# Conditioned hybrid block: recurrent heads, top-k attention and routed experts

A Trainium2 kernel in Tile, and a series of changes to it. Each change is traced through the code, then its result is given.

The kernel modulates the normalized input and projects it piece by piece on the PE, with float32 operands split into high and low float32r parts. Python generators for the indexer, the gated recurrent heads, the attention heads and the remaining modulation rows are interleaved with these pieces by `pump` and `drain`, which use the estimated engine times kept in `Pace`. Under `tc.manual_schedule()` each engine takes its instructions in the order in which the generators issue them. A generator yields the names that must be in `done` before it is resumed, and these names keep the few slots of each tile tag passing on in an order that can finish. After the output projection, tokens are gathered for each expert, the expert weights stream through the reused buffers in `spots`, and `further` handles experts with more than 128 tokens.

## The inputs

The reference program's inputs, by name, type and shape:

~~~text
x: float32 [1, 512, 1024]
c: float32 [1, 1024]
w_ada: float32 [1, 1024, 6144]
b_ada: float32 [1, 6144]
norm1_g: float32 [1, 1024]
norm2_g: float32 [1, 1024]
w_in: float32 [1, 1024, 4168]
lb_logits: float32 [2, 512]
rec_out_g: float32 [1, 512]
q_norm_g: float32 [1, 64]
k_norm_g: float32 [1, 64]
idx_k_norm_g: float32 [1, 64]
idx_k_norm_b: float32 [1, 64]
attn_out_g: float32 [1, 512]
rel_bias: float32 [32, 8]
w_out: float32 [1, 1024, 1024]
w_rg: float32 [1, 1024, 4]
b_rg: float32 [1, 4]
w_re: float32 [1, 1024, 16]
b_re: float32 [1, 16]
w1: float32 [1, 16, 1024, 512]
w3: float32 [1, 16, 1024, 512]
w2: float32 [1, 16, 512, 1024]
~~~

## The kernel

This version passes the check below. Parts that the changes do not touch are left out, as marked.

~~~python
from contextlib import ExitStack
import numpy as np
import concourse.bass as bass
import concourse.tile as tile
from concourse import mybir
from concourse._compat import with_exitstack
F32 = mybir.dt.float32
F32R = mybir.dt.float32r
BF16 = mybir.dt.bfloat16
I32 = mybir.dt.int32
U32 = mybir.dt.uint32
AF = mybir.ActivationFunctionType
OP = mybir.AluOpType
PSUM = bass.MemoryType.PSUM
DRAM = bass.MemoryType.DRAM
T, D, P = 512, 1024, 128
KT = D // P
EPS = 1e-6
BIG = 1e30
MARK = -3e38
LOW = -1e38
AHEAD, WPB, RING, DDB, MWB = 2, 3, 4, 5, 12
TMP = {"nl": 3, "pt": 4, "sq": 2, "zs": 2}
TAIL = "r0 r1 k0 q0 v0 r2 k1 q1 v1 r3 k2 q2 v2 k3 q3 v3"
YACT = True
PUMP = 8
HSTAG = 0
MARGIN = 0
REC_FIRST = False
TOPK_REST = 1400
OUT_ORDER = list(range(8)) if REC_FIRST else [4, 5, 6, 7, 0, 1, 2, 3]
IK_PIECE, IQ0, RF0, RQ0, RI0, RG0, AQ0, AK0, AV0 = 0, 1, 5, 9, 13, 17, 21, 25, 29
CST = {}
_off = 0
for _n, _w in (("ident", 128), ("tri", 128), ("tok", 4), ("slot", 128), ("desc", 16),
               ("bo64", 128), ("hmask", 448), ("sel2", 128)):
    CST[_n] = (_off, _off + _w)
    _off += _w
CST_W, CSM_W = CST["desc"][1], _off - CST["desc"][1]
VEC = {}
_off = 0
for _n, _w in (("c", 8), ("sc1b", 8), ("sh1b", 8), ("n1g", 8), ("lb0", 4), ("lb1", 4), ("recg", 4),
               ("qg", 1), ("kg", 1), ("ikg", 1), ("ikb", 1), ("attg", 4)):
    VEC[_n] = (_off, _off + _w)
    _off += _w
VEC_W = _off
DBG = {}
LOG = []
class Pace:
    RATE = {"pe": 0.417, "act": 0.84, "dve": 1.04, "pool": 1.95}
    def __init__(self):
        self.free = dict.fromkeys(("pe", "act", "dve", "pool", "dma"), 0.0)
        self.at = 0.0
        self.banks = []
    def engine(self, eng, name):
        return Paced(self, eng, name)
    def issue(self, name, n, passes=1):
        t = max(self.free[name], self.at) + 60 + n * passes * self.RATE[name]
        if name == "pe":
            t -= 60
        self.free[name] = t
        self.at = max(self.at, t)
    def move(self, size=1.0):
        t = max(self.free["dma"], self.at) + 1460 * size
        self.free["dma"] = t
        return t + 2000
class Paced:
    def __init__(self, pace, eng, name):
        self.pace, self.eng, self.name = pace, eng, name
    def __getattr__(self, op):
# ... lines 71 to 73 left out
        def call(*a, **k):
            r = f(*a, **k)
            o = k["out"] if "out" in k else a[0]
            n = int(np.prod(o.shape[1:]))
            if op in ("max", "activation"):
                n = int(np.prod(a[1].shape[1:])) + 260 * ("accum_out" in k)
            passes = 1
            if self.name == "pe":
                n = max(n, P)
                passes = 2 if op == "transpose" else (4 if a[1].dtype == F32 else 1) * o.shape[0] / P
            self.pace.issue(self.name, n, passes)
            return r
        return call
@with_exitstack
def hymba_kernel(ctx, tc, x, w_ada, w_in, w_out, w_r, w1, w3, w2, vec, rows, n2g, rb, rel, cst, t5, out):
    nc = tc.nc
    pace = Pace()
    sp = nc.sync
    act, dve, pool, pe = (pace.engine(e, n) for e, n in (
        (nc.scalar, "act"), (nc.vector, "dve"), (nc.gpsimd, "pool"), (nc.tensor, "pe")))
    ctx.enter_context(tc.manual_schedule())
    def dbg(name, ap):
        if name in DBG:
            sp.dma_start(DBG[name], ap)
    cp = ctx.enter_context(tc.tile_pool(name="cp", bufs=1))
    dp = ctx.enter_context(tc.tile_pool(name="dp", bufs=1, space=DRAM))
    wp = ctx.enter_context(tc.tile_pool(name="wp", bufs=WPB))
    ar = ctx.enter_context(tc.tile_pool(name="ar", bufs=1))
    mp = ctx.enter_context(tc.tile_pool(name="mp", bufs=1))
    mixer = ctx.enter_context(ExitStack())
    ps = mixer.enter_context(tc.tile_pool(name="ps", bufs=2, space=PSUM))
    def place4(tag, shape, dtype, name):
        return ar.tile(shape, dtype, tag=tag, name=name)
    def ring(name="raw"):
        return ar.tile([P, D], F32, tag="raw", name=name, bufs=RING)
    def bank(shape=None, tag="a", bufs=4):
        t = ps.tile(shape or [P, 512], F32, tag=tag, name=tag, bufs=bufs)
        if tag == "a":
            pace.banks.append(None)
            if len(pace.banks) > bufs:
                pace.at = max(pace.at, pace.banks[-1 - bufs] or 0.0)
        return t
    class Side:
        def __init__(self, gen, name):
            self.gen, self.name, self.ready, self.need = gen, name, pace.at, ()
    active, done = [], {}
    def spawn(gen, name=None, first=False):
        s = Side(gen, name)
        active.insert(0, s) if first else active.append(s)
    def eligible(s):
        if all(n in done for n in s.need):
            return max([s.ready] + [done[n] for n in s.need])
        return None
    def resume(s, t):
        keep, pace.at = pace.at, t
        try:
            s.need = next(s.gen) or ()
            s.ready = pace.at
        except StopIteration:
            active.remove(s)
            done[s.name] = pace.at
        for i in range(max(0, len(pace.banks) - 4), len(pace.banks)):
            if pace.banks[i] is None:
                pace.banks[i] = pace.at
        pace.at = keep
    def mark(name):
        done[name] = pace.at
    def pump():
        light = 0
        while light < PUMP:
            now = pace.free["pe"]
            if len(pace.banks) >= 4 and pace.banks[-4] > now:
                return
            for s in active:
                t = eligible(s)
                if t is not None and t + MARGIN <= now:
                    light += s.name[0] == "level"
                    resume(s, t)
                    break
            else:
                return
    def drain(*names):
        while active if not names else not all(n in done for n in names):
            t, _, s = min((t, i, s) for i, s in enumerate(active) for t in [eligible(s)] if t is not None)
            resume(s, t)
        if names:
            pace.free["pe"] = max(pace.free["pe"], *(done[n] for n in names))
    act.preload_act_table_set("natural_log_exp_and_others")
    cs = cp.tile([P, CST_W], F32, name="cs")
    vc = cp.tile([P, VEC_W], F32, name="vc")
    act.dma_start(vc, vec)
    act.dma_start(cs[:, 0:P], cst[:, 0:P])
    def C(n):
        a, b = CST[n]
        return cs[:, a:b] if b <= CST_W else csm[:, a - CST_W:b - CST_W]
    def V(n, j=None):
        a, b = VEC[n]
        return vc[:, a:b] if j is None else vc[:, a + j:a + j + 1]
    ident = C("ident")
    eps = cp.tile([P, 1], F32, name="eps")
    dve.memset(eps, EPS)
    ones = cp.tile([P, P], F32, name="ones")
    dve.memset(ones, 1.0)
    modD = dp.tile([8, 512], F32, name="modD")
    lineD = dp.tile([8, 640], F32, name="lineD")
    lineR = dp.tile([8, P, 640], F32, name="lineR")
    tabD = dp.tile([16, P, 12], F32, name="tabD")
    h2D = dp.tile([T, D], F32, name="h2D")
    def tmp(tag, name, shape=None, dtype=F32):
        return mp.tile(shape or [P, T], dtype, tag=tag, name=name, bufs=TMP[tag])
    def rstd_of(dst, src, scale):
        act.activation(dst, src, AF.Ln, bias=eps[0:dst.shape[0]], scale=scale)
        act.activation(dst, dst, AF.Exp, scale=-0.5)
    pair = [None] * KT
    fresh = lambda kt, name, dtype=F32: place4(f"B{kt}", [P, 2, T], dtype, name)
    def set_mix(kt, v):
        if DBG.get("mixT") is not None:
            sp.dma_start(DBG["mixT"][:, kt], v)
        pair[kt] = fresh(kt, "mix", F32R)
        act.copy(pair[kt][:, 0], v)
        dve.tensor_tensor(pair[kt][:, 1], v, pair[kt][:, 0].bitcast(F32), op=OP.subtract)
    cT = cp.tile([P, 8], F32, name="cT")
# ... lines 196 to 199 left out
    cB = cp.tile([P, 8, 32], F32, name="cB")
    dve.tensor_copy(cB, cT[:, :, None].to_broadcast([P, 8, 32]))
    def ada_mm(raw, bk, j, k):
        for hf in range(2):
            g = 2 * j + hf
            pe.matmul(bk[32 * g:32 * g + 32], cB[:, k], raw[:, hf * 512:hf * 512 + 512],
                      start=k == 0, stop=k == KT - 1)
    order = [IK_PIECE] + [IQ0 + j for j in range(4)]
    for h in range(4):
        order += [RF0 + h, RQ0 + h, RG0 + h]
    for s in TAIL.split():
        order.append({"k": AK0, "q": AQ0, "v": AV0, "r": RI0}[s[0]] + int(s[1]))
    NZ = len(order)
    stream = [w_in[i] for i in order] + [w_out[i] for i in OUT_ORDER]
    raws, ready = {}, {}
    def fetch(n):
        if n < len(stream) and n not in raws:
            t = ring()
            sp.dma_start(t, stream[n])
            raws[n] = t, pace.move()
    def split(n):
# ... lines 221 to 228 left out
        wh = wp.tile([P, D], F32R, tag="wh", name="wh")
        wl = wp.tile([P, D], F32R, tag="wl", name="wl")
# ... lines 231 to 235 left out
    g1b = mp.tile([P, D], F32, tag="g1b", name="g1b")
    ssq = cp.tile([P, 4], F32, name="ssq")
    gs1 = cp.tile([P, 2, 4], F32, name="gs1")
    sh1 = cp.tile([P, 2, 4], F32, name="sh1")
    hx = []
    with tc.tile_pool(name="hd", bufs=1) as hd:
        xnT = hd.tile([P, KT, T], F32, name="xnT")
        xt, ra = [], []
        for t in range(4):
            xt.append(hd.tile([P, D], F32, name="xt", bufs=4))
# ... lines 246 to 254 left out
        relb = hd.tile([32, 8], F32, name="relb")
        act.dma_start(relb, rel)
        t5s = hd.tile([32, 640], F32, name="t5s")
# ... lines 258 to 262 left out
        for t in range(4):
            xn.append(hd.tile([P, D], F32, name="xn", bufs=4))
# ... lines 265 to 272 left out
        line = hd.tile([8, 640], F32, name="line")
# ... lines 274 to 282 left out
        asb = hd.tile([P, 512], F32, name="asb")
# ... lines 284 to 286 left out
        for b in range(4):
            pe.matmul(at[:, b, 0:4], asb[:, b * P:(b + 1) * P], ident[:, 0:P:32], start=True, stop=True)
        V24 = lambda n: V(n).rearrange("p (j b) -> p j b", j=2)
        atv = at[:, :, 0:4].rearrange("p b j -> p j b")
        dve.tensor_tensor(gs1, atv[:, 0:2], V24("sc1b"), op=OP.add)
        dve.scalar_tensor_tensor(gs1, gs1, 1.0, V24("n1g"), op0=OP.add, op1=OP.mult)
        dve.tensor_tensor(sh1, atv[:, 2:4], V24("sh1b"), op=OP.add)
        for k in range(KT):
            hx.append(place4(f"A{k}", [P, 2, T], F32R, "hx"))
            j, b = divmod(k, 4)
            act.activation(hx[k][:, 0], xnT[:, k], AF.Identity, bias=sh1[:, j, b:b + 1], scale=gs1[:, j, b:b + 1])
            (pool if k % 2 else dve).tensor_scalar(xnT[:, k], xnT[:, k], gs1[:, j, b:b + 1], sh1[:, j, b:b + 1],
                                                   op0=OP.mult, op1=OP.add)
            if k:
# ... lines 301 to 303 left out
        for j in range(4):
            pool.dma_start(lineR[2 * j:2 * j + 2], lineD[2 * j:2 * j + 2, None, :].to_broadcast([2, P, 640]))
    pace.banks.clear()
    def mm3(o, ah, al, bh, bl, start, stop):
        pe.matmul(o, ah, bh, start=start, stop=False)
        pe.matmul(o, ah, bl, start=False, stop=False)
        pe.matmul(o, al, bh, start=False, stop=stop)
# ... lines 311 to 327 left out
    def turn(kind, n):
        i = counts.get(kind, 0)
        counts[kind] = i + 1
        return (kind, i), [(kind, i - n)] if i >= n else ()
    gp = mixer.enter_context(ExitStack())
    heads = gp.enter_context(tc.tile_pool(name="heads", bufs=1))
    csm = heads.tile([P, CSM_W], F32, name="csm")
# ... lines 335 to 337 left out
    on128 = heads.tile([P, P], F32, name="on128")
    dve.memset(on128, 1.0 / 128)
    on64 = heads.tile([P, P], F32, name="on64")
    dve.memset(on64, 1.0 / 64)
    identb = heads.tile([P, P], BF16, name="identb")
    dve.tensor_copy(identb, ident)
    scanm = heads.tile([P, T], F32, name="scanm")
    dve.memset(scanm, 1.0)
    dve.memset(scanm.rearrange("p (s c) -> p s c", s=4)[:, :, 0:1], 0.0)
    keys = lambda name, shape=None, dtype=F32R: heads.tile(shape or [P, 2, T], dtype, tag="kk", name=name, bufs=2)
    ikT = keys("ikT")
    iwT = heads.tile([P, 4, 8], F32, name="iwT")
    negm = heads.tile([P, 1280], BF16, name="negm")
    NB = [128 * (b + 1) for b in range(4)]
    NOFF = [0, 128, 384, 768]
    dve.memset(negm[:, 0:128], 0.0)
    dve.memset(negm[0:64, 64:128], BIG)
    def ik_gen(z, zn):
        zs = tmp("zs", "zs")
        act.copy(zs, z)
        mark(zn)
        yield
        mu = bank()
# ... lines 361 to 379 left out
    score = [None, heads.tile([P, 256], F32, name="score1"), scores[:, 0:384], scores[:, 512:1024]]
    def iq_gen(j, z, zn):
        iqT = pair[4 + j] = fresh(4 + j, "iq", F32R)
        act.copy(iqT[:, 0], z)
        dve.tensor_tensor(iqT[:, 1], z, iqT[:, 0].bitcast(F32), op=OP.subtract)
        mark(zn)
        yield ["ik"] + ([f"iq{j - 1}"] if j else [])
        for b in range(1, 4):
            n = NB[b]
# ... lines 389 to 393 left out
            for i in range(2):
# ... lines 395 to 397 left out
                if j == 0 and i == 0:
                    dve.tensor_scalar(score[b], r[:, :n], w, None, op0=OP.mult)
                else:
                    dve.scalar_tensor_tensor(score[b], r[:, :n], w, score[b], op0=OP.mult, op1=OP.add)
            yield
    m8 = heads.tile([P, 3, 8], F32, name="m8")
# ... lines 404 to 417 left out
    lbc = cp.tile([P, 2, 4], F32, name="lbc")
    lbm = cp.tile([P, 4], F32, name="lbm")
# ... lines 420 to 427 left out
    qgn = cp.tile([P, 1], F32, name="qgn")
    dve.tensor_scalar(qgn, V("qg"), -0.125, None, op0=OP.mult)
    def work(name, shape=None, bufs=2):
        return heads.tile(shape or [P, T], F32, tag=name, name=name, bufs=bufs)
    atn = [work(f"atn{i}", [P, 4, P], 1) for i in range(2)]
    for a in atn:
        pool.memset(a, 0.0)
    fT, vR = [None] * 4, [None] * 4
    def sigmoid(z):
        s = tmp("nl", "sg")
        act.activation(s, z, AF.Sigmoid)
        return s
    def rf_gen(h, z, zn):
        s = sigmoid(z)
        mark(zn)
        fT[h] = work("f", bufs=4)
        dve.tensor_scalar(fT[h], s, lbc[:, 1, h:h + 1], lbc[:, 0, h:h + 1], op0=OP.mult, op1=OP.add)
        yield
    def rq_gen(h, z, zn):
        s = sigmoid(z)
        pair[h] = fresh(h, "qg")
        dve.tensor_tensor(pair[h][:, 0], z, s, op=OP.mult)
        mark(zn)
        yield
    def rg_gen(h, z, zn):
        s = sigmoid(z)
        dve.scalar_tensor_tensor(pair[h][:, 1], z, V("recg", h), s, op0=OP.mult, op1=OP.mult)
        mark(zn)
        yield
    def value_gen(z, zn, put, need2=()):
        me, need = turn("zs", TMP["zs"])
        zs = tmp("zs", "zs")
        act.copy(zs, z)
        mark(zn)
        yield need2
        pv = bank([P, 4, P])
        for t in range(4):
            pe.transpose(pv[:, t], zs[:, t * P:(t + 1) * P], ident)
        put(pv)
        mark(me)
    def ri_gen(h, z, zn):
        def put(pv):
            vR[h] = work("v", [P, 4, P])
            act.copy(vR[h], pv)
        return value_gen(z, zn, put, [("hgrn", h - 2)] if h > 1 else ())
    def level_gen(l, k, q, qf, b, an):
        m = 1 << l
        if l == 0:
            lt, rt = k, qf.rearrange("p (s c) -> p s c", s=4)
        else:
            me, need = turn("dd", DDB)
            yield need
            dd = work("dd", bufs=DDB)
            bv = b.rearrange("p (n c) -> p n c", c=2 * m)
            dv = dd.rearrange("p (n c) -> p n c", c=2 * m)
            kv = k.rearrange("p (n c) -> p n c", c=2 * m)
            qv = q.rearrange("p (n c) -> p n c", c=2 * m)
            pool.tensor_tensor(dv, bv, bv[:, :, m - 1:m].to_broadcast([P, T // (2 * m), 2 * m]), op=OP.subtract)
            act.activation(dv[:, :, 0:m], dv[:, :, 0:m], AF.Exp, scale=-1.0)
            act.activation(dv[:, :, m:], dv[:, :, m:], AF.Exp)
            dve.tensor_tensor(dv[:, :, 0:m], dv[:, :, 0:m], kv[:, :, 0:m], op=OP.mult)
            dve.tensor_tensor(dv[:, :, m:], dv[:, :, m:], qv[:, :, m:], op=OP.mult)
            yield
            lt = dd
            rt = dd.rearrange("p (s n c) -> p s n c", s=4, c=2 * m)[:, :, :, m:]
        pg = bank([P, 4, 64])
        for t in range(4):
            pe.matmul(pg[:, t], lt[:, t * P:(t + 1) * P], rt[:, t], start=True, stop=True)
        n = 64 // m
        ov = an.rearrange("p s (n c) -> p s n c", c=2 * m)[:, :, :, m:]
        gv = pg.rearrange("p s (n c) -> p s n c", c=m)
        mv = hmask[:, 64 * l:64 * l + 64].rearrange("p (n c) -> p n c", c=m)
        dve.copy_predicated(ov, mv[:, None].to_broadcast([P, 4, n, m]), gv)
        if l:
            mark(me)
        yield
    def hgrn_gen(h):
        yield [("f", i) for i in range(4)] + [("q", i) for i in range(4)] + [("g", i) for i in range(4)] + (
            [("hgrn", h - 2)] if h > 1 else ["ada1"]) + [("level", h - 1, l) for l in range(7) if h and HSTAG]
        f, q, g = fT[h], pair[h][:, 0], pair[h][:, 1]
        b = work("b")
        lf = work("eb")
        act.activation(lf, f, AF.Ln)
        qf = work("qf", [P, T // 2])
        dve.tensor_tensor(qf, q[:, 1::2], f[:, 1::2], op=OP.mult)
        k = f
# ... lines 514 to 517 left out
        for l in range(7):
            spawn(level_gen(l, k, q, qf, b, an), ("level", h, l))
        me, need = turn("dd", DDB)
        yield need
        dd = work("dd", bufs=DDB)
        bv = b.rearrange("p (s c) -> p s c", s=4)
        dv = dd.rearrange("p (s c) -> p s c", s=4)
        pool.tensor_tensor(dv[:, 0:3], bv[:, 0:3], bv[:, 0:3, 127:128].to_broadcast([P, 3, P]), op=OP.subtract)
        act.activation(dv[:, 0:3], dv[:, 0:3], AF.Exp, scale=-1.0)
        dve.tensor_tensor(dd[:, :384], dd[:, :384], k[:, :384], op=OP.mult)
        yield
        pk = bank([P, 4, P])
        for t in range(3):
            pe.transpose(pk[:, t], dd[:, t * P:(t + 1) * P], ident)
        keT = work("keT", [P, 3, P])
        act.copy(keT, pk[:, 0:3])
        mark(me)
# ... lines 535 to 538 left out
        dve.copy_predicated(an, idm[:, None, :].to_broadcast([P, 4, P]), pg)
        eb = work("eb")
        act.activation(eb, b, AF.Exp)
        yield [("v_r", h)]
        v = vR[h]
        pS = bank([P, 4, P])
        for t in range(3):
            pe.matmul(pS[:, t], keT[:, t], v[:, t], start=True, stop=True)
        S = work("S", [P, 3, P])
        dve.tensor_copy(S[:, 0], pS[:, 0])
        for t in (1, 2):
            dve.scalar_tensor_tensor(S[:, t], S[:, t - 1], eb[:, t * P + 127:t * P + 128], pS[:, t],
                                     op0=OP.mult, op1=OP.add)
        dve.tensor_tensor(eb[:, P:], q[:, P:], eb[:, P:], op=OP.mult)
        yield [("level", h, l) for l in range(7)] + [("o", h - 1) if h else "ada0"]
        po = bank(tag="o", bufs=1)
        for t in range(4):
            tt = slice(t * P, (t + 1) * P)
            pe.matmul(po[:, tt], v[:, t], an[:, t], start=True, stop=t == 0)
            if t:
                pe.matmul(po[:, tt], S[:, t - 1], eb[:, tt], start=False, stop=True)
        me, need = turn("sq", TMP["sq"])
        yield need
        sq = tmp("sq", "sq")
        act.activation(sq, po, AF.Square)
        yield
        ms = bank()
# ... lines 566 to 568 left out
        mark(("o", h))
        pool.tensor_tensor(sq, sq, g, op=OP.mult)
        set_mix(h, sq)
        mark(me)
    kT = [None] * 4
    def qk_gen(j, lst, g, z, zn):
        if lst is kT:
            yield [("att", j - 2)] if j > 1 else ["iq3"] if j == 0 else ["topk"]
        me, need = turn("sq", TMP["sq"])
        yield need
# ... lines 579 to 584 left out
        dve.scalar_tensor_tensor(sq, z, g, sq, op0=OP.mult, op1=OP.mult)
        mark(zn)
        lst[j] = keys("k") if lst is kT else fresh(4 + j, "q", F32R)
        act.copy(lst[j][:, 0], sq)
        dve.tensor_tensor(lst[j][:, 1], sq, lst[j][:, 0].bitcast(F32), op=OP.subtract)
        mark(me)
    qT = [None] * 4
    vT = [None] * 4
    def av_gen(j, z, zn):
        def put(pv):
            vT[j] = work("vv", [P, 4, P])
            act.copy(vT[j], pv)
        return value_gen(z, zn, put)
    def unit_gen(j, b, i, u, Wb, den, nmx, PT, pts):
        n = NB[b]
        r = slice(64 * i, 64 * i + 64)
# ... lines 601 to 605 left out
        nl = tmp("nl", "nl")
        dve.tensor_tensor_reduce(nl[:, :n], pl[:, :n], Wb[:, i, 384 - P * b:512], 1.0, 3e38,
                                 OP.add, OP.min, nmx[:, b, i:i + 1])
        act.activation(nl[:, :n], nl[:, :n], AF.Exp, scale=-1.0, bias=nmx[:, b, i:i + 1],
                       accum_out=den[:, b, i:i + 1])
        me, need = turn("pt", TMP["pt"])
# ... lines 612 to 616 left out
        PT[b, i] = tmp("pt", "PT")
        (act.copy if i else dve.tensor_copy)(PT[b, i][:, :n], pt[:, 0:b + 1].rearrange("p a b -> p (a b)"))
        mark(("nl", j, b, i))
        if i:
            yield [("unit", j, b, 0)]
            for kc in range(b + 1):
                for s in range(2):
                    pe.matmul(u[64 * s:64 * s + 64, b * P:(b + 1) * P], vT[j][:, kc, 64 * s:64 * s + 64],
                              PT[b, s][:, kc * P:(kc + 1) * P], start=kc == 0, stop=kc == b)
            mark(pts[b, 0])
            mark(pts[b, 1])
    units = []
    def attend_gen(j):
        yield [("bias", j - 1) if j else "ada1"]
        Wb = work("Wb", [P, 2, T], 1)
        pool.dma_start(Wb, bass.AP(tensor=lineR.tensor, offset=lineR.offset + 127 + 2 * j * P * 640,
                                   ap=[[639, P], [P * 640, 2], [1, T]]))
        yield [("ak", j), ("aq", j), ("av", j), "topk", *([("u", j - 1)] if j else ())]
        den = work("den", [P, 4, 2])
        nmx = work("nmx", [P, 4, 2])
        u = bank(tag="u", bufs=1)
        PT, pts = {}, {}
        for b in range(4):
            for i in range(2):
                if len(units) >= TMP["nl"]:
                    yield [("nl",) + units[-TMP["nl"]]]
                units.append((j, b, i))
                spawn(unit_gen(j, b, i, u, Wb, den, nmx, PT, pts), ("unit", j, b, i))
        yield [("nl", j, 3, 1)]
        mark(("bias", j))
        yield [("unit", j, b, i) for b in range(4) for i in range(2)]
        me, need = turn("sq", TMP["sq"])
        yield need
        pd = bank([P, 4, P])
        for b in range(4):
            pe.transpose(pd[0:2, b], den[:, b], ident)
        d2 = work("d2", [2, T], 1)
        act.activation(d2, pd[0:2].rearrange("p a b -> p (a b)"), AF.Square, scale=EPS ** 0.5)
        sq = tmp("sq", "sq")
        act.activation(sq, u, AF.Square)
        yield
        ms = bank()
        pe.matmul(ms, C("bo64"), sq, start=True, stop=False)
        pe.matmul(ms, C("sel2")[0:2], d2, start=False, stop=True)
        act.activation(sq, ms, AF.Ln)
        act.activation(sq, sq, AF.Exp, scale=-0.5)
        dve.scalar_tensor_tensor(sq, u, V("attg", j), sq, op0=OP.mult, op1=OP.mult)
        mark(("u", j))
        set_mix(4 + j, sq)
        mark(me)
    def ada_gen(i, parts, tag, after):
        yield after
        cols = [p * D + hf * 512 for p in parts for hf in range(2)]
        items = [(g, k) for g in range(4) for k in range(KT)]
        got = {}
        def load(n):
            if n < len(items):
                g, k = items[n]
                got[n] = work("dd", bufs=DDB), pace.move(0.5)
                sp.dma_start(got[n][0], w_ada[k * P:(k + 1) * P, cols[g]:cols[g] + 512])
        for n in range(DDB):
            load(n)
        bk = bank(tag=tag, bufs=1)
        both = work("Wb", [P, 2, T], 1)
        bs = tmp("pt", "bs")
        dve.memset(bs, 0.0)
        pool.dma_start(bs[0:P:32], rows[4 * i:4 * i + 4, :])
        for n, (g, k) in enumerate(items):
            t, at = got.pop(n)
            pace.at = max(pace.at, at)
            yield
            if k == 0:
                acc = both[:, g % 2]
                pool.tensor_scalar(acc, t, cT[:, 0:1], 0.0, op0=OP.mult, op1=OP.add)
            else:
                pool.tensor_scalar(t, t, cT[:, k:k + 1], 0.0, op0=OP.mult, op1=OP.add)
                pool.tensor_tensor(acc, acc, t, op=OP.add)
            load(n + DDB)
            if k == KT - 1:
                pace.at += 3000
                yield
                pe.matmul(bk[32 * g:32 * g + 32], ones[:, 0:32], acc, start=True, stop=True)
        yield
        dve.tensor_tensor(bs, bk, bs, op=OP.add)
        pool.dma_start(modD[4 * i:4 * i + 4], bs[0:P:32])
        if i == 0:
            mod_rows(g1b, 0)
    def mod_rows(dst, r):
        pool.dma_start(dst, bass.AP(tensor=modD.tensor, offset=modD.offset + r * 512, ap=[[0, P], [1, D]]))
    spawn(topk_gen(), "topk")
    spawn(ada_gen(0, (2, 3), "o", ["ik"]), "ada0")
    spawn(ada_gen(1, (4, 5), "u", ["ada0"]), "ada1")
    kinds = [(IK_PIECE, lambda j, *z: ik_gen(*z), lambda j: "ik"), (IQ0, iq_gen, lambda j: f"iq{j}"),
             (RF0, rf_gen, lambda j: ("f", j)), (RQ0, rq_gen, lambda j: ("q", j)),
             (RI0, ri_gen, lambda j: ("v_r", j)), (RG0, rg_gen, lambda j: ("g", j)),
             (AQ0, lambda j, *z: qk_gen(j, qT, qgn, *z), lambda j: ("aq", j)),
             (AK0, lambda j, *z: qk_gen(j, kT, V("kg"), *z), lambda j: ("ak", j)),
             (AV0, av_gen, lambda j: ("av", j))]
    for n, i in enumerate(order):
        z = zpiece(n)
        base, gen, name = max((k for k in kinds if k[0] <= i), key=lambda k: k[0])
        j = i - base
        spawn(gen(j, z, ("z", n)), name(j), first=True)
        if i == RG0 + 3:
            drain(*[(c, j) for c in "fqg" for j in range(4)])
            nc.scalar.preload_act_table_set("natural_log_exp_and_others")
            for h in range(4):
                spawn(hgrn_gen(h), ("hgrn", h))
        if base == AV0:
            spawn(attend_gen(j), ("att", j))
    xm = [place4(f"A{t}", [P, D], F32, "xm") for t in range(4)]
    for t in range(4):
        sp.dma_start(xm[t], x[t * P:(t + 1) * P, :])
    gs2b, sh2b, g2b = (place4(f"A{4 + i}", [P, D], F32, n) for i, n in enumerate(("gs2b", "sh2b", "g2b")))
    rbb = mp.tile([P, 20], F32, name="rbb")
    wr = mp.tile([P, KT, 20], F32, name="wr")
    L = mp.tile([P, 4, 20], F32, name="L")
    ss2 = mp.tile([P, 4], F32, name="ss2")
    cb = mp.tile([P, 20], F32, name="cb")
    pool.dma_start(rbb, bass.AP(tensor=rb.tensor, offset=rb.offset, ap=[[0, P], [1, 20]]))
    pool.dma_start(wr.rearrange("p k c -> p (k c)"), w_r)
    pieces = []
    for e in range(17):
        if e < 16:
            pieces += [(w1, e, q) for q in range(4)] + [(w3, e, q) for q in range(4)]
        if e:
            pieces += [(w2, e - 1, q) for q in range(4)]
    NP = len(pieces)
    late = [0, 1, 2, 3] if REC_FIRST else [4, 5, 6, 7]
    spots = [lambda: mw.tile([P, D], F32, tag="w", name="w", bufs=MWB)] * MWB
    spots += [ring] * RING
    spots += [lambda i=i: place4(f"B{i}", [P, D], F32, "w") for i in range(8) if i not in late]
    spots += [lambda i=i: place4(f"A{i}", [P, D], F32, "w") for i in (0, 1, 2, 3, 4, 5, 7)]
    spots += [lambda i=i: place4(f"B{i}", [P, D], F32, "w") for i in late]
    spots += [lambda: mp.tile([P, D], F32, tag="g1b", name="w")]
    NS = len(spots)
    held, split_w = {}, {}
    def load(n):
        if n < NP and n not in held:
            src, e, q = pieces[n]
            held[n] = spots[n % NS]()
            sp.dma_start(held[n], src[e][:, q * D:(q + 1) * D])
    def loads(n):
        for i in range(n):
            load(i)
    def rows_gen():
        yield ["ada1", ("o", 3)]
        mod_rows(gs2b, 4)
        mod_rows(sh2b, 2)
        mod_rows(g2b, 6)
        n2b = place4("A7", [P, D], F32, "n2b")
        sp.dma_start(n2b, bass.AP(tensor=n2g.tensor, offset=n2g.offset, ap=[[0, P], [1, D]]))
        pace.at += 6000
        yield
        dve.scalar_tensor_tensor(gs2b, gs2b, 1.0, n2b, op0=OP.add, op1=OP.mult)
        yield
        pc = bank(tag="o", bufs=1)
        for kh in range(2):
            shT, gsT = tmp("zs", "shT"), tmp("zs", "gsT")
            for src, dst in ((sh2b, shT), (gs2b, gsT)):
                pt = bank([P, 4, P])
                for k in range(4):
                    pe.transpose(pt[:, k], src[:, (4 * kh + k) * P:(4 * kh + k + 1) * P], ident)
# ... lines 780 to 789 left out
    def post_gen(t):
        yield ["rows"]
        h2 = place4(f"B{late[t % 2]}", [P, D], F32, "h2")
        act.activation(h2, xm[t], AF.Square, accum_out=ss2[:, t:t + 1])
        rstd_of(ss2[:, t:t + 1], ss2[:, t:t + 1], 1.0 / D)
        hT = place4(f"B{late[2 + t % 2]}", [P, KT, P], F32, "hT")
        for kh in range(2):
            pt = bank([P, 4, P])
            for k in range(4):
                pe.transpose(pt[:, k], xm[t][:, (kh * 4 + k) * P:(kh * 4 + k + 1) * P], ident)
            (act.copy if kh else dve.tensor_copy)(hT[:, kh * 4:kh * 4 + 4], pt)
        act.dma_start(out[t * P:(t + 1) * P, :], xm[t])
        yield
# ... lines 803 to 810 left out
    for half in range(2):
        kts = late if half == 0 else [k for k in range(8) if k not in late]
        if half == 0:
            drain(*[("hgrn", h) if REC_FIRST else ("att", h) for h in range(4)])
        else:
            drain()
            gp.close()
            mw = ctx.enter_context(tc.tile_pool(name="mw", bufs=1, reuse_waits="tile"))
            loads(MWB)
        for c in range(2):
            cc = slice(c * 512, (c + 1) * 512)
# ... lines 822 to 838 left out
    drain()
    loads(MWB + RING + 4)
    dbg("L", L)
    AX = mybir.AxisListType.X
    G, E = L[:, :, 0:4], L[:, :, 4:20]
    def small(n, name):
        return mw.tile([P, 4, n], F32, name=name)
    def first_max(src, n, name):
        mx = small(1, name + "m")
        oh = small(n, name + "o")
        dve.reduce_max(mx, src, axis=AX)
        dve.tensor_tensor(oh, src, mx.to_broadcast([P, 4, n]), op=OP.is_equal)
        dve.tensor_tensor(oh, oh, C("desc")[:, None, 16 - n:16].to_broadcast([P, 4, n]), op=OP.mult)
        m2 = small(1, name + "n")
        dve.reduce_max(m2, oh, axis=AX)
        dve.tensor_tensor(oh, oh, m2.to_broadcast([P, 4, n]), op=OP.is_equal)
        return mx, oh
# ... lines 856 to 892 left out
    cnt = mw.tile([P, 16], F32, name="cnt")
    tokb = C("tok")[:, :, None].to_broadcast([P, 4, 16])
    pair2 = mw.tile([P, 4, 16, 2], F32, name="pair")
# ... lines 896 to 904 left out
    cmx = mw.tile([P, 1], I32, name="cmx")
    dve.reduce_max(cmx, cnt, axis=AX)
    idx = mw.tile([P, 16], I32, name="idx")
    wts = mw.tile([P, 16], F32, name="wts")
    mixer.close()
    loads(NS)
    pq = ctx.enter_context(tc.tile_pool(name="pq", bufs=1, space=PSUM))
    def split2(n):
        if n >= NP or n in split_w:
            return
        raw = held[n]
        wh = wp.tile([P, D], F32R, tag="wh", name="wh")
        wl = wp.tile([P, D], F32R, tag="wl", name="wl")
        act.copy(wh, raw)
        dve.tensor_tensor(wl, raw, wh.bitcast(F32), op=OP.subtract)
        split_w[n] = wh, wl
        load(n + NS)
    count = [0]
    def piece():
        n = count[0]
        count[0] += 1
        for i in range(WPB):
            split2(n + i)
        return split_w.pop(n)
    pI = pq.tile([P, 16, 2], F32, tag="i", name="pI")
    OH, XE, XT, HS, HT = {}, {}, {}, {}, {}
    def match(e):
        OH[e] = tmp("pt", "oh", [P, 4, P])
        dve.tensor_tensor(OH[e], C("slot")[:, None, :].to_broadcast([P, 4, P]),
                           pos[:, :, e:e + 1].to_broadcast([P, 4, P]), op=OP.is_equal)
    def place(e):
        oh = OH.pop(e)
        for t in range(4):
            pe.matmul(pI[:, e], oh[:, t], pair2[:, t, e], start=t == 0, stop=t == 3)
        dve.tensor_copy(idx[:, e:e + 1], pI[:, e, 0:1])
        dve.tensor_copy(wts[:, e:e + 1], pI[:, e, 1:2])
    def gather(e):
        XE[e] = mw.tile([P, D], F32, tag="xe", name="xe", bufs=1)
        pool.indirect_dma_start(out=XE[e], out_offset=None, in_=h2D,
                                in_offset=bass.IndirectOffsetOnAxis(ap=idx[:, e:e + 1], axis=0))
    def turn(e):
        xe = XE.pop(e)
        xh = mw.tile([P, KT, P], F32R, tag="xh", name="xh", bufs=1)
        xl = mw.tile([P, KT, P], F32R, tag="xl", name="xl", bufs=1)
        for kh in range(2):
            pt = pq.tile([P, 4, P], F32, tag="t", name="pt", bufs=2)
            ks = slice(kh * 4, kh * 4 + 4)
            for k in range(4):
                pe.transpose(pt[:, k], xe[:, (kh * 4 + k) * P:(kh * 4 + k + 1) * P], ident)
            act.copy(xh[:, ks], pt)
            dve.tensor_tensor(xl[:, ks], pt, xh[:, ks].bitcast(F32), op=OP.subtract)
        XT[e] = xh, xl
    def up(e, w):
        xh, xl = XT[e]
        o = pq.tile([P, 512], F32, tag=f"h{w}", name="h")
        for n in range(4):
            wh, wl = piece()
            for i in range(2):
                k = 2 * n + i
                c = slice(512 * i, 512 * i + 512)
                mm3(o, xh[:, k], xl[:, k], wh[:, c], wl[:, c], k == 0, k == KT - 1)
        return o
    def act_mul(e, h1, h3):
        s = tmp("nl", "s")
        act.activation(s, h1, AF.Silu)
        dve.tensor_tensor(s, s, h3, op=OP.mult)
        HS[e] = s
    def turn_h(e):
        s = HS.pop(e)
        a = tmp("sq", "hh", [P, 4, P], F32R)
        b = tmp("zs", "hl", [P, 4, P], F32R)
        pt = pq.tile([P, 4, P], F32, tag="t", name="pt", bufs=2)
        for k in range(4):
            pe.transpose(pt[:, k], s[:, k * P:(k + 1) * P], ident)
        act.copy(a, pt)
        dve.tensor_tensor(b, pt, a.bitcast(F32), op=OP.subtract)
        HT[e] = a, b
    def down(e, mid=None):
        a, b = HT.pop(e)
        o = [pq.tile([P, 512], F32, tag=f"y{c}", name="y") for c in range(2)]
# ... lines 985 to 991 left out
        y = mw.tile([P, D], F32, tag="yo", name="yo", bufs=1)
# ... lines 993 to 1002 left out
    def further():
        tab = mw.tile([P, 16, 4, 3], F32, tag="w", name="tab", bufs=MWB)
# ... lines 1005 to 1008 left out
        for c in range(1, 4):
            with tc.For_i(0, 16) as e:
                one = bass.ds(e, 1)
                te = mw.tile([P, 4, 3], F32, name="te")
                sp.dma_start(te.rearrange("p t c -> p (t c)"), tabD[one].rearrange("e p c -> (e p) c"))
                oh = mw.tile([P, 4, P], F32, tag="oh", name="oh", bufs=2)
                for t in range(4):
                    dve.tensor_scalar(oh[:, t], C("slot"), float(P * c), te[:, t, 0:1], op0=OP.add, op1=OP.is_equal)
                pI = pq.tile([P, 512], F32, tag="y0", name="pI")
                for t in range(4):
                    pe.matmul(pI[:, 0:2], oh[:, t], te[:, t, 1:3], start=t == 0, stop=t == 3)
                ix = mw.tile([P, 1], I32, name="ix")
                wt = mw.tile([P, 1], F32, name="wt")
                dve.tensor_copy(ix, pI[:, 0:1])
                dve.tensor_copy(wt, pI[:, 1:2])
                xe = mw.tile([P, D], F32, tag="xe", name="xe", bufs=1)
                pool.indirect_dma_start(out=xe, out_offset=None, in_=h2D,
                                        in_offset=bass.IndirectOffsetOnAxis(ap=ix, axis=0))
                xT = mw.tile([P, KT, P], F32, tag="w", name="xTf", bufs=MWB)
                for kh in range(2):
                    pt = pq.tile([P, 4, P], F32, tag="t", name="pt", bufs=2)
# ... lines 1030 to 1033 left out
                for src in (w1, w3):
                    o = pq.tile([P, 512], F32, tag=f"h{src is w3:d}", name="h")
                    for n in range(4):
                        raw = mw.tile([P, D], F32, tag="w", name="raw", bufs=MWB)
# ... lines 1038 to 1042 left out
                s = mw.tile([P, 512], F32, tag="s", name="s", bufs=1)
                act.activation(s, hs[0], AF.Silu)
                dve.tensor_tensor(s, s, hs[1], op=OP.mult)
                hT = mw.tile([P, 4, P], F32, tag="w", name="hTf", bufs=MWB)
                pt = pq.tile([P, 4, P], F32, tag="t", name="pt", bufs=2)
# ... lines 1048 to 1050 left out
                o = [pq.tile([P, 512], F32, tag=f"y{i}", name="y") for i in range(2)]
                for k in range(4):
                    raw = mw.tile([P, D], F32, tag="w", name="raw", bufs=MWB)
# ... lines 1054 to 1056 left out
                y = mw.tile([P, D], F32, tag="yo", name="yo", bufs=1)
# ... lines 1058 to 1089 left out
def _constants():
    c = np.zeros((P, CST_W + CSM_W), np.float32)
    def put(n, a):
        o = CST[n][0]
        c[:a.shape[0], o:o + a.shape[1]] = a
# ... lines 1095 to 1117 left out
def _layout(a):
# ... lines 1119 to 1122 left out
    def piece(cols):
        return cols.reshape(KT, P, P).transpose(1, 0, 2).reshape(P, KT * P)
# ... lines 1125 to 1132 left out
    v = np.zeros((P, VEC_W), np.float32)
    def put(n, b):
        v[:, VEC[n][0]:VEC[n][1]] = b.reshape(VEC[n][1] - VEC[n][0], P).T
    ba = a["b_ada"][0].reshape(6, D)
# ... lines 1137 to 1153 left out
_INS = ["x", "w_ada", "w_in", "w_out", "w_r", "w1", "w3", "w2", "vec", "rows", "n2g", "rb", "rel", "cst", "t5"]
def kernel(**inputs):
    import concourse.bacc as bacc
    from concourse.bass_utils import run_bass_kernel_spmd
    arrays = _layout({n: np.asarray(a) for n, a in inputs.items()})
    nc = bacc.Bacc("TRN2", target_bir_lowering=False, num_devices=1)
    args = [nc.dram_tensor(f"in_{n}_dram", arrays[n].shape, mybir.dt.from_np(arrays[n].dtype),
                           kind="ExternalInput").ap() for n in _INS]
    out = nc.dram_tensor("out_0_dram", (T, D), F32, kind="ExternalOutput").ap()
    with tile.TileContext(nc) as tc:
        hymba_kernel(tc, *args, out)
    r = run_bass_kernel_spmd(nc, [{f"in_{n}_dram": arrays[n] for n in _INS}], core_ids=[0])
    return r.results[0]["out_0_dram"].reshape(1, T, D)
~~~

## The check

Each version is built for the chip and then run in the instruction-level simulator with its race detector on. The run must end, and the outputs must be finite and agree with the reference within bounds. A version can fail by a data race (a PSUM bank conflict among them), a semaphore race, a deadlock, NaN or inf, wrong values, a read of memory that it has not written, or a refusal by the build. The simulator fills memory that was never written with NaN and refuses most reads of bytes that still belong to an earlier tile. Tile gives a tile its slot at its first write; tiles of one tag take their slots in the order in which the code first writes them, while other ready work may be reordered; a deadlock over slots is found when the kernel is built.

## Change 1, to the kernel above

~~~diff
--- before.py
+++ after.py
@@ -454,12 +454,12 @@
         dve.scalar_tensor_tensor(pair[h][:, 1], z, V("recg", h), s, op0=OP.mult, op1=OP.mult)
         mark(zn)
         yield
-    def value_gen(z, zn, put, need2=()):
+    def value_gen(z, zn, put):
         me, need = turn("zs", TMP["zs"])
         zs = tmp("zs", "zs")
         act.copy(zs, z)
         mark(zn)
-        yield need2
+        yield
         pv = bank([P, 4, P])
         for t in range(4):
             pe.transpose(pv[:, t], zs[:, t * P:(t + 1) * P], ident)
@@ -469,7 +469,7 @@
         def put(pv):
             vR[h] = work("v", [P, 4, P])
             act.copy(vR[h], pv)
-        return value_gen(z, zn, put, [("hgrn", h - 2)] if h > 1 else ())
+        return value_gen(z, zn, put)
     def level_gen(l, k, q, qf, b, an):
         m = 1 << l
         if l == 0:
@@ -627,11 +627,12 @@
             mark(pts[b, 1])
     units = []
     def attend_gen(j):
-        yield [("bias", j - 1) if j else "ada1"]
+        if j:
+            yield [("bias", j - 1)]
         Wb = work("Wb", [P, 2, T], 1)
         pool.dma_start(Wb, bass.AP(tensor=lineR.tensor, offset=lineR.offset + 127 + 2 * j * P * 640,
                                    ap=[[639, P], [P * 640, 2], [1, T]]))
-        yield [("ak", j), ("aq", j), ("av", j), "topk", *([("u", j - 1)] if j else ())]
+        yield [("ak", j), ("aq", j), ("av", j), "topk", ("u", j - 1) if j else "ada1"]
         den = work("den", [P, 4, 2])
         nmx = work("nmx", [P, 4, 2])
         u = bank(tag="u", bufs=1)
~~~

The change removes `need2`, so `ri_gen` no longer waits for `("hgrn", h - 2)`, and moves the `"ada1"` wait of `attend_gen(0)` below its `Wb` load. Two things are to be checked: whether the last reads of each `vR[h - 2]` are issued before `vR[h]` needs its slot, and whether the `Wb` slot passes between `both` of `ada_gen` and `Wb` of `attend_gen(0)` without a circular wait.

Tag `"v"` has two slots, filled by `vR[0]` and `vR[1]`. `vR[0]` is last read by the `po` matmuls of `hgrn_gen(0)`, whose first yield needs `"ada1"`. Without `need2` nothing holds back the copy into `vR[2]`. That is a fault, but `r2` is piece 22 of `order`; `attend_gen(0)` is spawned after `v0`, piece 21, and is met first.

`"Wb"` has one slot. Each of the eight `g` groups up to `"ada1"` costs 15 Pool instructions of 60 + 512 x 1.95 = 1058 ns and a 3000 ns pause, 151 µs in all after `"ik"`. Pieces 1 to 21, at 24 matmuls of 214 ns, cost 108 µs. `attend_gen(0)` now puts its `Wb` load on the Pool queue while `both` holds the slot.

The load waits for the matmul reading the last `acc` in `both`. That `acc` needs `pool.tensor_tensor(acc, acc, t, op=OP.add)`, behind the load on Pool. By the Trainium skill's "DMA: Bandwidth & Descriptors", the issuing sequencer does the waiting, so Pool blocks itself.

Verdict: it deadlocks.

Result: the version deadlocked.

~~~text
DeadlockException: Deadlock detected!
Tile Wb_1640 (needed by I-1641, InstDMACopy from kernel.py::633) is waiting for a slot of tag 'Wb' (without tag= or offset=, a tile's tag is its name) of pool 'heads' (bufs=1); all of that tag's slots are held by Wb_1330.
Tile dd_1660 (needed by I-1661, InstDMACopy from kernel.py::677) is waiting for a slot of tag 'dd' (without tag= or offset=, a tile's tag is its name) of pool 'heads' (bufs=5); all of that tag's slots are held by dd_1548, dd_1567, dd_1594, dd_1613, dd_1638.
Tile v_1704 (needed by I-1705, InstTensorCopy from kernel.py::75) is waiting for a slot of tag 'v' (without tag= or offset=, a tile's tag is its name) of pool 'heads' (bufs=2); all of that tag's slots are held by v_1416, v_1473.
[cut]
~~~

## Change 2, to the kernel above

~~~diff
--- before.py
+++ after.py
@@ -459,7 +459,7 @@
         zs = tmp("zs", "zs")
         act.copy(zs, z)
         mark(zn)
-        yield need2
+        yield
         pv = bank([P, 4, P])
         for t in range(4):
             pe.transpose(pv[:, t], zs[:, t * P:(t + 1) * P], ident)
~~~

The change makes `value_gen` yield without `need2`, so the transposes and `put` of `ri_gen` no longer wait for `("hgrn", h - 2)`. Two things are to be checked: whether each `zs` tile has its transposes issued before a later `zs` needs that slot, and whether the matmuls of `hgrn_gen(h - 2)` that read `vR[h - 2]` are issued before the copy into `vR[h]` needs its slot.

`value_gen` copies `z` into a `zs` slot in one resume and issues the four transposes in the next. After the bare `yield` that next resume needs no name, so these transposes wait for no `hgrn_gen`. The `zs` slots are not what stops the kernel.

Tag `"v"` has two slots, filled by `vR[0]` and `vR[1]`. `vR[0]` is read by the `pS` and `po` matmuls of `hgrn_gen(0)`, whose first yield needs `"ada1"`. In `Pace` time the eight `g` groups of the two `ada_gen` each cost 15 Pool instructions of 1058 ns and a 3000 ns pause: 151 µs after `"ik"`. Pieces 1 to 22, ending with `r2`, cost 24 matmuls of 214 ns each: 113 µs. So the copy into `vR[2]` is issued on ACT ahead of `hgrn_gen(0)`.

The copy waits for the slot of `vR[0]`. That slot waits for the `pS` matmuls, which read `keT`. `act.copy(keT, pk[:, 0:3])` stands behind the copy on ACT, a strict FIFO in the Trainium skill's "PSUM — Partial Sum Buffer". The circle is closed.

Verdict: it deadlocks.

Result: the version deadlocked.

~~~text
DeadlockException: Deadlock detected!
Tile v_1702 (needed by I-1703, InstTensorCopy from kernel.py::75) is waiting for a slot of tag 'v' (without tag= or offset=, a tile's tag is its name) of pool 'heads' (bufs=2); all of that tag's slots are held by v_1416, v_1473.
Tile raw_1740 (needed by I-1741, InstDMACopy from kernel.py::218) is waiting for a slot of tag 'raw' (without tag= or offset=, a tile's tag is its name) of pool 'ar' (bufs=4); all of that tag's slots are held by raw_1514, raw_1576, raw_1628, raw_1689.
If the tiles on a line above must be live at the same time, raise bufs= for their tag or give some of them another tag.
  line 1163, in kernel: with tile.TileContext(nc) as tc:
~~~

## Change 3, to the kernel above

~~~diff
--- before.py
+++ after.py
@@ -550,7 +550,7 @@
             dve.scalar_tensor_tensor(S[:, t], S[:, t - 1], eb[:, t * P + 127:t * P + 128], pS[:, t],
                                      op0=OP.mult, op1=OP.add)
         dve.tensor_tensor(eb[:, P:], q[:, P:], eb[:, P:], op=OP.mult)
-        yield [("level", h, l) for l in range(7)] + [("o", h - 1) if h else "ada0"]
+        yield [("level", h, l) for l in range(7)] + ([("o", h - 1)] if h else [])
         po = bank(tag="o", bufs=1)
         for t in range(4):
             tt = slice(t * P, (t + 1) * P)
~~~

The change drops `"ada0"` from the names that `hgrn_gen(0)` waits for before it takes the `"o"` bank for `po`. Two things are to be checked: whether `bk` of `ada_gen(0)` has its last read issued before `po` of `hgrn_gen(0)` is first written, and whether each later `po` is first written only after the preceding head's last read of its own `po`.

`bk` of `ada_gen(0)` takes the one slot of tag `"o"`. Its last reader is `dve.tensor_tensor(bs, bk, bs, op=OP.add)`, issued before the generator ends and `resume` enters `"ada0"` into `done`. `ada_gen(1)` is spawned with `["ada0"]` as `after` and starts with `yield after`, so `"ada1"` enters `done` later still. For `h` of 0 the first yield of `hgrn_gen` lists `"ada1"`, and `eligible`, used by both `pump` and `drain`, returns None until every listed name is done. The read of `bk` is therefore issued long before `po` exists. The `ready` time of `hgrn_gen(0)` is also no less than `done["ada0"]`, so its estimated times stay the same.

For heads 1 to 3 the list still holds `("o", h - 1)`. Head `h - 1` executes `mark(("o", h))` after its `AF.Square` of `po`; after the mark it touches only `sq`, `g` and the `set_mix` tiles. Each `po` thus follows all reads of the one before, and no `po` waits for an instruction issued later.

Verdict: it passes the check.

Result: the version passed the check.

## Change 4, to the kernel above

~~~diff
--- before.py
+++ after.py
@@ -677,7 +677,6 @@
         for n in range(DDB):
             load(n)
         bk = bank(tag=tag, bufs=1)
-        both = work("Wb", [P, 2, T], 1)
         bs = tmp("pt", "bs")
         dve.memset(bs, 0.0)
         pool.dma_start(bs[0:P:32], rows[4 * i:4 * i + 4, :])
@@ -686,7 +685,7 @@
             pace.at = max(pace.at, at)
             yield
             if k == 0:
-                acc = both[:, g % 2]
+                acc = work("v")
                 pool.tensor_scalar(acc, t, cT[:, 0:1], 0.0, op0=OP.mult, op1=OP.add)
             else:
                 pool.tensor_scalar(t, t, cT[:, k:k + 1], 0.0, op0=OP.mult, op1=OP.add)
~~~

The change removes `both` from `ada_gen` and takes `acc` for each `g` from the two-slot tag `"v"` instead of `"Wb"`. Two things are to be checked: whether the matmul reading each `acc` is issued before a later tile of `"v"` needs that slot, and whether `acc` of `ada_gen(1)` and `vR` of `ri_gen` share the slots without a circular wait through `"ada1"` and `hgrn_gen`.

Each `acc` is built over eight items and read by `pe.matmul(bk[32 * g:32 * g + 32], ones[:, 0:32], acc, start=True, stop=True)`. The next `g` takes its `acc` only after that matmul is issued, so `ada_gen` alone keeps one `acc` in use, and two slots suffice for it.

`vR[0]` and `vR[1]` claim the same two slots until `hgrn_gen(0)` and `hgrn_gen(1)` read them, and both generators first need `"ada1"`. A group costs 15 Pool instructions of 1058 ns and a 3000 ns pause, 18.9 µs, so the eighth `acc` starts 132 µs after `"ik"`. Pieces 1 to 18, at 24 matmuls of 214 ns, cost 92 µs. `r1` is piece 18, and its `need2` is empty.

ACT thus stands at the copy into `vR[1]` with the slots held by `vR[0]` and an `acc`. Handing over that `acc` opens nothing: the next `acc` on Pool then faces `vR[0]` and `vR[1]`. Their last readers, the `po` matmuls, need `pool.tensor_tensor(dv, bv,` of `level_gen`, issued after `"ada1"` and so behind that `acc`.

Verdict: it deadlocks.

Result: the version deadlocked.

~~~text
DeadlockException: Deadlock detected!
Tile v_1476 (needed by I-1477, InstTensorCopy from kernel.py::75) is waiting for a slot of tag 'v' (without tag= or offset=, a tile's tag is its name) of pool 'heads' (bufs=2); all of that tag's slots are held by v_1348, v_1419.
Tile raw_1517 (needed by I-1518, InstDMACopy from kernel.py::218) is waiting for a slot of tag 'raw' (without tag= or offset=, a tile's tag is its name) of pool 'ar' (bufs=4); all of that tag's slots are held by raw_1290, raw_1360, raw_1402, raw_1463.
If the tiles on a line above must be live at the same time, raise bufs= for their tag or give some of them another tag.
  line 1162, in kernel: with tile.TileContext(nc) as tc:
~~~
